# First-layer modulation rewritten: all weight strips resident, work split over three engines, and phase semaphores cleared by range

A Trainium2 kernel in raw Bass, reviewed for correctness before it was run.

## The reference

~~~python
import math
import jax
import jax.numpy as jnp
from jax import lax
import numpy as np
D_MODEL = 1024
BATCH = 1
SEQ = 1024
DEPTH = 4
F32 = jnp.float32
GRID_W = 64
CTX_LEN = 256
N_MIXERS = 3
N_LAYERS_RWKV = (DEPTH + 2) // 3
N_LAYERS_NA = (DEPTH + 1) // 3
N_LAYERS_S5 = DEPTH // 3
D_INNER = D_MODEL
NORM_EPS = 1e-6
RWKV_HEAD_DIM = 64
RWKV_HEADS = D_INNER // RWKV_HEAD_DIM
RWKV_DECAY_LORA = 64
RWKV_ICLR_LORA = 64
RWKV_GN_EPS = 64e-5
RWKV_N_MIX = 6
NA_HEAD_DIM = 64
NA_HEADS = D_INNER // NA_HEAD_DIM
NA_KH_MAX = 8
NA_KW = 16
S5_GROUP = 16
S5_GROUPS = D_INNER // S5_GROUP
S5_STATE = 64
S5_DT_MIN = 1e-3
S5_DT_MAX = 1e-1
kernel_name = "hybrid_rwkv7_natten_s5_prefix_block"
def _rms_norm(x, g):
    xf = x.astype(F32)
    y = xf * lax.rsqrt(jnp.mean(xf * xf, axis=-1, keepdims=True) + NORM_EPS)
    return (y * g.astype(F32)).astype(x.dtype)
def _head_rms(x, g):
    xf = x.astype(F32)
    y = xf * lax.rsqrt(jnp.mean(xf * xf, axis=-1, keepdims=True) + NORM_EPS)
    return (y * g.astype(F32)).astype(x.dtype)
def _head_l2norm(x, n_heads):
    xf = x.astype(F32).reshape(x.shape[:-1] + (n_heads, -1))
    n = jnp.sqrt(jnp.sum(xf * xf, axis=-1, keepdims=True))
    return (xf / jnp.maximum(n, 1e-12)).reshape(x.shape)
def _centred_shift(h):
    prev = jnp.pad(h[:, :-1], ((0, 0), (1, 0), (0, 0)))
    nxt = jnp.pad(h[:, 1:], ((0, 0), (0, 1), (0, 0)))
    return 0.5 * (prev + nxt)
def _seg_flip(a, n_ctx, axis):
    a_c, a_l = jnp.split(a, [n_ctx], axis=axis)
    return jnp.concatenate([jnp.flip(a_c, axis), jnp.flip(a_l, axis)], axis=axis)
def _rwkv7_step(state, inp):
    r, w, k, v, kk, a = inp
    sa = jnp.einsum("dbhvk,dbhk->dbhv", state, kk)
    state = (state * w[..., None, :] - sa[..., None] * (kk * a)[..., None, :]
             + v[..., None] * k[..., None, :])
    return state, jnp.einsum("dbhvk,dbhk->dbhv", state, r)
def _complex_affine_combine(e1, e2):
    a1r, a1i, b1r, b1i = e1
    a2r, a2i, b2r, b2i = e2
    return (a2r * a1r - a2i * a1i,
            a2r * a1i + a2i * a1r,
            a2r * b1r - a2i * b1i + b2r,
            a2r * b1i + a2i * b1r + b2i)
def _rwkv7_mixer(hc, hx, mu, w_rkvg, w0, w1, w2, a0, a1, a2, k_k, k_a, r_k,
                 ln_w, ln_b, w_out, need_ctx):
    dt = hx.dtype
    n_ctx = hc.shape[1]
    h = jnp.concatenate([hc, hx], axis=1)
    bsz, t_all, _ = h.shape
    xx = jnp.concatenate([_centred_shift(hc), _centred_shift(hx)], axis=1) - h
    xs = h[None] + xx[None] * mu[:, None, None, :]
    r, k, v, g = jnp.einsum("nbtd,nde->nbte", xs[:4], w_rkvg)
    dec_lora = jnp.einsum("sbtr,sre->sbte",
                          jnp.tanh(jnp.einsum("btd,sdr->sbtr", xs[4], w1)), w2)
    w_log = -jax.nn.softplus(-(w0[:, None, None, :] + dec_lora).astype(F32)) - 0.5
    decay = jnp.exp(-jnp.exp(w_log))
    iclr = jax.nn.sigmoid((a0[:, None, None, :] + jnp.einsum(
        "sbtr,sre->sbte", jnp.einsum("btd,sdr->sbtr", xs[5], a1), a2)).astype(F32))
    kk = _head_l2norm(k * k_k, RWKV_HEADS)
    k_dir = k.astype(F32)[None] * (1.0 + (iclr - 1.0) * k_a.astype(F32))
    def to_scan(a):
        a = jnp.stack([a[0], _seg_flip(a[1], n_ctx, 1)]).astype(F32)
        return a.reshape(2, bsz, t_all, RWKV_HEADS, RWKV_HEAD_DIM).transpose(2, 0, 1, 3, 4)
    def shared(a):
        return to_scan(jnp.stack([a, a]))
    s0 = jnp.zeros((2, bsz, RWKV_HEADS, RWKV_HEAD_DIM, RWKV_HEAD_DIM), F32)
    _, y = lax.scan(_rwkv7_step, s0, (shared(r), to_scan(decay), to_scan(k_dir),
                                      shared(v), shared(kk), to_scan(iclr)))
    y = y.transpose(1, 2, 0, 3, 4)
    y = y[0] + _seg_flip(y[1], n_ctx, 1)
    if not need_ctx:
        y, r, k, v, g = (a[:, n_ctx:] for a in (y, r, k, v, g))
    def heads(a):
        return a.astype(F32).reshape(a.shape[0], a.shape[1], RWKV_HEADS, RWKV_HEAD_DIM)
    mean = jnp.mean(y, axis=-1, keepdims=True)
    var = jnp.mean(jnp.square(y - mean), axis=-1, keepdims=True)
    yn = ((y - mean) * lax.rsqrt(var + RWKV_GN_EPS)
          * ln_w.astype(F32).reshape(RWKV_HEADS, RWKV_HEAD_DIM)
          + ln_b.astype(F32).reshape(RWKV_HEADS, RWKV_HEAD_DIM))
    bonus = jnp.sum(heads(r) * heads(k) * r_k.astype(F32), axis=-1, keepdims=True) * heads(v)
    o = (yn + bonus).reshape(bsz, -1, D_INNER) * jax.nn.silu(g.astype(F32))
    o = o.astype(dt) @ w_out
    if need_ctx:
        return o[:, :n_ctx], o[:, n_ctx:]
    return None, o
def _na_mixer(hc, hx, w_in, q_g, k_g, rpb, w_out, need_ctx):
    dt = hx.dtype
    bsz, n_lat, _ = hx.shape
    n_ctx = hc.shape[1]
    rows = n_lat // GRID_W
    kh = min(NA_KH_MAX, rows)
    n_nb = kh * NA_KW
    scale = NA_HEAD_DIM ** -0.5
    def project(h):
        q, k, v, z = jnp.split(h @ w_in, 4, axis=-1)
        split = lambda a: a.reshape(a.shape[0], a.shape[1], NA_HEADS, NA_HEAD_DIM)
        return _head_rms(split(q), q_g), _head_rms(split(k), k_g), split(v), z
    qc, kc, vc, zc = project(hc)
    qx, kx, vx, zx = project(hx)
    kc_h = kc.transpose(0, 2, 1, 3)
    vc_h = vc.transpose(0, 2, 1, 3)
    grid = lambda a: a.reshape(bsz, rows, GRID_W, NA_HEADS, NA_HEAD_DIM).transpose(0, 3, 1, 2, 4)
    qg, kg, vg = grid(qx), grid(kx), grid(vx)
    row_start = jnp.clip(jnp.arange(rows) - kh // 2, 0, rows - kh)
    cols = jnp.arange(GRID_W)
    col_idx = (jnp.clip(cols - NA_KW // 2, 0, GRID_W - NA_KW)[:, None]
               + jnp.arange(NA_KW)[None, :])
    rpb_cols = rpb[:, :, col_idx - cols[:, None] + NA_KW - 1].astype(F32)
    def row_block(i):
        r0 = row_start[i]
        qi = lax.dynamic_index_in_dim(qg, i, axis=2, keepdims=False)
        k_nb = lax.dynamic_slice_in_dim(kg, r0, kh, axis=2)[:, :, :, col_idx]
        v_nb = lax.dynamic_slice_in_dim(vg, r0, kh, axis=2)[:, :, :, col_idx]
        bias = jnp.take(rpb_cols, r0 + jnp.arange(kh) - i + NA_KH_MAX - 1,
                        axis=1).transpose(0, 2, 1, 3)
        s_nb = jnp.einsum("bhqd,bhrqcd->bhqrc", qi, k_nb).astype(F32) * scale + bias[None]
        s_ctx = jnp.einsum("bhqd,bhld->bhql", qi, kc_h).astype(F32) * scale
        p = jax.nn.softmax(jnp.concatenate(
            [s_nb.reshape(bsz, NA_HEADS, GRID_W, n_nb), s_ctx], axis=-1), axis=-1).astype(dt)
        p_nb = p[..., :n_nb].reshape(bsz, NA_HEADS, GRID_W, kh, NA_KW)
        return (jnp.einsum("bhqrc,bhrqcd->bhqd", p_nb, v_nb)
                + jnp.einsum("bhql,bhld->bhqd", p[..., n_nb:], vc_h))
    o_x = lax.map(row_block, jnp.arange(rows))
    o_x = o_x.transpose(1, 0, 3, 2, 4).reshape(bsz, n_lat, D_INNER)
    out_x = (o_x * jax.nn.silu(zx)) @ w_out
    if not need_ctx:
        return None, out_x
    qc_h = qc.transpose(0, 2, 1, 3)
    p_c = jax.nn.softmax(jnp.einsum("bhqd,bhkd->bhqk", qc_h, kc_h).astype(F32) * scale,
                         axis=-1).astype(dt)
    o_c = jnp.einsum("bhqk,bhkd->bhqd", p_c, vc_h).transpose(0, 2, 1, 3).reshape(bsz, n_ctx, D_INNER)
    return (o_c * jax.nn.silu(zc)) @ w_out, out_x
def _s5_mixer(hc, hx, w_in, lam_re, lam_im, log_dt, b_re, b_im, c_re, c_im, d_skip,
              w_glu, b_glu, w_out, need_ctx):
    dt = hx.dtype
    n_ctx = hc.shape[1]
    h = jnp.concatenate([hc, hx], axis=1)
    bsz, t_all, _ = h.shape
    u, z = jnp.split(h @ w_in, 2, axis=-1)
    u_t = jnp.swapaxes(u.astype(F32).reshape(bsz, t_all, S5_GROUPS, S5_GROUP), 0, 1)
    br, bi = b_re.astype(F32), b_im.astype(F32)
    cr, ci = c_re.astype(F32), c_im.astype(F32)
    y = jnp.zeros_like(u_t)
    for s in range(2):
        lr, li = lam_re[s].astype(F32), lam_im[s].astype(F32)
        step = jnp.exp(log_dt[s].astype(F32))[:, None]
        mag = jnp.exp(lr * step)
        ar, ai = mag * jnp.cos(li * step), mag * jnp.sin(li * step)
        den = lr * lr + li * li
        qr = ((ar - 1.0) * lr + ai * li) / den
        qi = (ai * lr - (ar - 1.0) * li) / den
        bbr = qr[..., None] * br - qi[..., None] * bi
        bbi = qr[..., None] * bi + qi[..., None] * br
        u_s = u_t if s == 0 else _seg_flip(u_t, n_ctx, 0)
        bu_r = jnp.einsum("gpc,tbgc->tbgp", bbr, u_s)
        bu_i = jnp.einsum("gpc,tbgc->tbgp", bbi, u_s)
        a_shape = (t_all, 1, S5_GROUPS, S5_STATE)
        _, _, xr, xi = lax.associative_scan(
            _complex_affine_combine,
            (jnp.broadcast_to(ar, a_shape), jnp.broadcast_to(ai, a_shape), bu_r, bu_i), axis=0)
        y_s = jnp.einsum("gcp,tbgp->tbgc", cr, xr) - jnp.einsum("gcp,tbgp->tbgc", ci, xi)
        y = y + (y_s if s == 0 else _seg_flip(y_s, n_ctx, 0))
    y = jnp.swapaxes(y, 0, 1).reshape(bsz, t_all, D_INNER) + d_skip.astype(F32) * u.astype(F32)
    if not need_ctx:
        y, z = y[:, n_ctx:], z[:, n_ctx:]
    y = jax.nn.gelu(y).astype(dt)
    y = y * jax.nn.sigmoid(y @ w_glu + b_glu)
    o = (y * jax.nn.silu(z)) @ w_out
    if need_ctx:
        return o[:, :n_ctx], o[:, n_ctx:]
    return None, o
def setup_inputs(seed: int = 0) -> dict:
    key = jax.random.key(seed)
    keys = iter(jax.random.split(key, 64))
    nrm = lambda shape, s: jax.random.normal(next(keys), shape, F32) * s
    D, E = D_MODEL, D_INNER
    na, nb, nc = N_LAYERS_RWKV, N_LAYERS_NA, N_LAYERS_S5
    inp = {}
    inp["x"] = nrm((BATCH, SEQ, D), 1.0)
    inp["c"] = nrm((BATCH, D), 1.0)
    inp["ctx"] = nrm((BATCH, CTX_LEN, D), 1.0)
    inp["c_ctx"] = nrm((D,), 1.0)
    inp["norm_g"] = 1.0 + nrm((DEPTH, D), 0.02)
    inp["w_mod"] = nrm((DEPTH, D, 3 * D), 0.5 * D ** -0.5)
    inp["b_mod"] = nrm((DEPTH, 3 * D), 0.02)
    inp["rwkv_mu"] = jax.random.uniform(next(keys), (na, RWKV_N_MIX, D), F32)
    inp["rwkv_w_rkvg"] = nrm((na, 4, D, E), D ** -0.5)
    ramp = -6.0 + 5.0 * jnp.linspace(0.0, 1.0, E, dtype=F32)
    inp["rwkv_w0"] = ramp[None, None, :] + nrm((na, 2, E), 0.1)
    inp["rwkv_w1"] = nrm((na, 2, D, RWKV_DECAY_LORA), D ** -0.5)
    inp["rwkv_w2"] = nrm((na, 2, RWKV_DECAY_LORA, E), 0.1 * RWKV_DECAY_LORA ** -0.5)
    inp["rwkv_a0"] = nrm((na, 2, E), 0.1)
    inp["rwkv_a1"] = nrm((na, 2, D, RWKV_ICLR_LORA), D ** -0.5)
    inp["rwkv_a2"] = nrm((na, 2, RWKV_ICLR_LORA, E), 0.1 * RWKV_ICLR_LORA ** -0.5)
    inp["rwkv_k_k"] = 0.85 + nrm((na, E), 0.02)
    inp["rwkv_k_a"] = 1.0 + nrm((na, E), 0.02)
    inp["rwkv_r_k"] = nrm((na, RWKV_HEADS, RWKV_HEAD_DIM), 0.1)
    inp["rwkv_ln_w"] = 1.0 + nrm((na, E), 0.02)
    inp["rwkv_ln_b"] = nrm((na, E), 0.02)
    inp["rwkv_w_out"] = nrm((na, E, D), E ** -0.5)
    inp["na_w_in"] = nrm((nb, D, 4 * E), D ** -0.5)
    inp["na_q_g"] = 1.0 + nrm((nb, NA_HEAD_DIM), 0.02)
    inp["na_k_g"] = 1.0 + nrm((nb, NA_HEAD_DIM), 0.02)
    inp["na_rpb"] = nrm((nb, NA_HEADS, 2 * NA_KH_MAX - 1, 2 * NA_KW - 1), 0.1)
    inp["na_w_out"] = nrm((nb, E, D), E ** -0.5)
    inp["s5_w_in"] = nrm((nc, D, 2 * E), D ** -0.5)
    inp["s5_lam_re"] = -0.5 + nrm((nc, 2, S5_GROUPS, S5_STATE), 0.01)
    inp["s5_lam_im"] = (math.pi * jnp.arange(S5_STATE, dtype=F32))[None, None, None, :] + nrm(
        (nc, 2, S5_GROUPS, S5_STATE), 0.01)
    inp["s5_log_dt"] = jax.random.uniform(next(keys), (nc, 2, S5_GROUPS), F32,
                                          math.log(S5_DT_MIN), math.log(S5_DT_MAX))
    inp["s5_b_re"] = nrm((nc, S5_GROUPS, S5_STATE, S5_GROUP), (2 * S5_GROUP) ** -0.5)
    inp["s5_b_im"] = nrm((nc, S5_GROUPS, S5_STATE, S5_GROUP), (2 * S5_GROUP) ** -0.5)
    inp["s5_c_re"] = nrm((nc, S5_GROUPS, S5_GROUP, S5_STATE), S5_STATE ** -0.5)
    inp["s5_c_im"] = nrm((nc, S5_GROUPS, S5_GROUP, S5_STATE), S5_STATE ** -0.5)
    inp["s5_d"] = nrm((nc, E), 0.5)
    inp["s5_w_glu"] = nrm((nc, E, E), E ** -0.5)
    inp["s5_b_glu"] = nrm((nc, E), 0.02)
    inp["s5_w_out"] = nrm((nc, E, D), E ** -0.5)
    return inp
def reference(x, c, ctx, c_ctx, norm_g, w_mod, b_mod,
              rwkv_mu, rwkv_w_rkvg, rwkv_w0, rwkv_w1, rwkv_w2, rwkv_a0, rwkv_a1, rwkv_a2,
              rwkv_k_k, rwkv_k_a, rwkv_r_k, rwkv_ln_w, rwkv_ln_b, rwkv_w_out,
              na_w_in, na_q_g, na_k_g, na_rpb, na_w_out,
              s5_w_in, s5_lam_re, s5_lam_im, s5_log_dt, s5_b_re, s5_b_im, s5_c_re, s5_c_im,
              s5_d, s5_w_glu, s5_b_glu, s5_w_out):
    dt = x.dtype
    silu_c = jax.nn.silu(c.astype(F32))
    silu_cc = jax.nn.silu(c_ctx.astype(F32))
    for i in range(DEPTH):
        kind, j = i % N_MIXERS, i // N_MIXERS
        need_ctx = i < DEPTH - 1
        wm, bm = w_mod[i].astype(F32), b_mod[i].astype(F32)
        mod_x = (silu_c @ wm + bm).astype(dt)
        mod_c = (silu_cc @ wm + bm).astype(dt)
        shift_x, scale_x, gate_x = jnp.split(mod_x[:, None, :], 3, axis=-1)
        shift_c, scale_c, gate_c = jnp.split(mod_c, 3, axis=-1)
        hx = _rms_norm(x, norm_g[i]) * (1.0 + scale_x) + shift_x
        hc = _rms_norm(ctx, norm_g[i]) * (1.0 + scale_c) + shift_c
        if kind == 0:
            oc, ox = _rwkv7_mixer(hc, hx, rwkv_mu[j], rwkv_w_rkvg[j], rwkv_w0[j], rwkv_w1[j],
                                  rwkv_w2[j], rwkv_a0[j], rwkv_a1[j], rwkv_a2[j], rwkv_k_k[j],
                                  rwkv_k_a[j], rwkv_r_k[j], rwkv_ln_w[j], rwkv_ln_b[j],
                                  rwkv_w_out[j], need_ctx)
        elif kind == 1:
            oc, ox = _na_mixer(hc, hx, na_w_in[j], na_q_g[j], na_k_g[j], na_rpb[j],
                               na_w_out[j], need_ctx)
        else:
            oc, ox = _s5_mixer(hc, hx, s5_w_in[j], s5_lam_re[j], s5_lam_im[j], s5_log_dt[j],
                               s5_b_re[j], s5_b_im[j], s5_c_re[j], s5_c_im[j], s5_d[j],
                               s5_w_glu[j], s5_b_glu[j], s5_w_out[j], need_ctx)
        x = x + gate_x * ox
        if need_ctx:
            ctx = ctx + gate_c * oc
    return x
_drawn_inputs = setup_inputs
def setup_inputs(seed=0):
    import zlib
    import numpy as np
    out = dict(_drawn_inputs(seed))
    spreads = {}
    factors = {'norm_g': 6.587,
     'b_mod': 2.731,
     'rwkv_w1': 8.0,
     'rwkv_w2': 8.0,
     'rwkv_a0': 22.873,
     'rwkv_a1': 7.574,
     'rwkv_a2': 7.522,
     'rwkv_k_k': 47.648,
     'rwkv_k_a': 50.04,
     'rwkv_ln_w': 64.0,
     'rwkv_ln_b': 64.0,
     'na_q_g': 21.951,
     'na_k_g': 8.0,
     'na_rpb': 40.288,
     's5_lam_re': 64.0,
     's5_lam_im': 37.024,
     's5_log_dt': 50.512,
     's5_b_re': 54.064,
     's5_b_im': 52.728,
     's5_c_re': 51.64,
     's5_c_im': 51.856,
     's5_w_glu': 8.0,
     's5_b_glu': 200.0}
    for name, (base, spread) in spreads.items():
        noise = np.random.default_rng([zlib.crc32(name.encode()), seed]).standard_normal(out[name].shape)
        drawn = base * np.exp(spread * noise) if base else spread * noise
        out[name] = jnp.asarray(drawn.astype(out[name].dtype))
    for name, factor in factors.items():
        out[name] = (out[name] * factor).astype(out[name].dtype)
    return out
~~~

## The kernel before

This version passed the check below.

Parts that the change does not touch are left out, as marked.

~~~python
import numpy as np
import concourse.bass as bass
from concourse import mybir
from contextlib import ExitStack
F32 = mybir.dt.float32
I32 = mybir.dt.int32
ALU = mybir.AluOpType
ACT = mybir.ActivationFunctionType
AXX = mybir.AxisListType.X
D = 1024
P = 128
MODS = 3 * D // P
KT = D // P
NCTX, NLAT = 256, 1024
T = NCTX + NLAT
SEGS = [(0, NCTX), (NCTX, T)]
BANK = 512
CHUNKS = [(0, 512), (512, 1024), (1024, T)]
EPS = 1e-6
GN_EPS = 64e-5
DECAY = float(np.exp(-0.5))
C = 64
NCH = T // C
W = 128
NPAR = 15
(P_MU, P_W0, P_A0, P_KK, P_KA, P_RK, P_LNW, P_LNB) = (0, 6, 8, 10, 11, 12, 13, 14)
class Arena:
    def __init__(self, tensor, cols):
        self.tensor, self.cols, self.at = tensor, cols, 0
    def take(self, *shape):
        n = int(np.prod(shape))
        assert self.at + n <= self.cols, f"arena: {self.at} + {n} > {self.cols}"
        v = self.tensor[:, self.at:self.at + n]
        self.at += n
        if len(shape) == 2:
            v = v.rearrange("p (a b) -> p a b", b=shape[1])
        if len(shape) == 3:
            v = v.rearrange("p (a b c) -> p a b c", b=shape[1], c=shape[2])
        if len(shape) == 4:
            v = v.rearrange("p (a b c d) -> p a b c d", b=shape[1], c=shape[2], d=shape[3])
        return v
class Phase:
    def __init__(self, nc):
        self.nc, self.sems, self.credits, self.stack = nc, [], [], ExitStack()
    def __enter__(self):
        return self
    def semaphore(self, name, credit=0):
        self.sems.append(self.stack.enter_context(self.nc.semaphore(name)))
        if credit:
            self.credits.append((self.sems[-1], credit))
        return self.sems[-1]
    def block(self):
        for s, credit in self.credits:
            self.nc.gpsimd.sem_inc(s, credit)
        self.region = self.nc.Block()
        return self.region.__enter__()
    def __exit__(self, *error):
        self.region.__exit__(*error)
        if error[0] is None:
            for s in self.sems:
                self.nc.gpsimd.sem_clear(s)
        self.stack.__exit__(*error)
class Ctx:
    pass
def hold(k, eng):
    eng.sem_inc(k.held, 1)
def flat(v):
    return v.rearrange("p a b -> p (a b)")
def dram_tile(ap, i):
    return ap[bass.ds(i, 1)].rearrange("o p c -> (o p) c")
def load_constants(nc, loads):
    with Phase(nc) as es:
        loaded = es.semaphore("constants_loaded")
        block = es.block()
        @block.sync
        def _(sp):
            for dst, src in loads:
                sp.dma_start(dst, src).then_inc(loaded, 16)
            sp.wait_ge(loaded, 16 * len(loads))
def scale_ready(nc, k, l):
    for s in range(2):
        sc = k.mod[:, l * MODS + KT:l * MODS + 2 * KT, s]
        nc.vector.scalar_tensor_tensor(sc, sc, 1.0, k.norm_g[:, l * KT:(l + 1) * KT], ALU.add, ALU.mult)
class HiddenModulation:
    def __init__(self, nc, k, es, layer, m):
        self.nc, self.k, self.layer, self.m = nc, k, layer, m
        self.turns = MODS // m
        self.strips = k.arena.take(m, KT * P)
        self.first, self.part, self.acc = k.arena.take(4, P), k.arena.take(2, P), k.arena.take(m, P)
        self.w_in, self.mm, self.ev = es.semaphore("hm_w_in"), es.semaphore("hm_mm", 1), es.semaphore("hm_ev", 1)
        self.weighted = es.semaphore("hm_weighted")
    def sync_part(self, sp, i):
        sp.wait_ge(self.mm, i + 1)
        for q in range(self.m):
            sp.dma_start(self.strips[:, q, :],
                         dram_tile(self.k.w_mod, i * self.m + (self.layer * MODS + q))).then_inc(self.w_in, 16)
    def pool_part(self, pool, i):
        def times(out, strip, c, s):
            n = out.shape[1]
            self.nc.gpsimd.tensor_tensor(out, strip[:, c:c + n, :], self.k.cond[:, c:c + n, s:s + 1].to_broadcast([P, n, P]), ALU.mult)
        def plus(out, a, b):
            self.nc.gpsimd.tensor_tensor(out, a, b, ALU.add)
        pool.wait_ge(self.w_in, i * (16 * self.m) + 16 * self.m)
        hold(self.k, pool)
        for q in range(self.m):
            w = self.strips[:, q, :].rearrange("p (c o) -> p c o", o=P)
            times(self.first, w, 0, 0)
            times(self.part, w, 4, 0)
            pool.drain()
            plus(self.first[:, 0:2, :], self.first[:, 0:2, :], self.part)
            pool.drain()
            times(self.part, w, 6, 0)
            pool.drain()
            plus(self.first[:, 2:4, :], self.first[:, 2:4, :], self.part)
            times(w[:, 0:4, :], w, 0, 1)
            times(w[:, 4:8, :], w, 4, 1)
            pool.drain()
            plus(self.first[:, 0:2, :], self.first[:, 0:2, :], self.first[:, 2:4, :])
            plus(w[:, 0:4, :], w[:, 0:4, :], w[:, 4:8, :])
            pool.drain()
            plus(self.acc[:, q, :], self.first[:, 0, :], self.first[:, 1, :])
            plus(w[:, 0:2, :], w[:, 0:2, :], w[:, 2:4, :])
            pool.drain()
            plus(w[:, 0, :], w[:, 0, :], w[:, 1, :])
        pool.drain().then_inc(self.weighted, 1)
    def tensor_part(self, pe, i):
        pe.wait_ge(self.weighted, i + 1)
        pe.wait_ge(self.ev, i + 1)
        for q in range(self.m):
            for s, sums in enumerate((self.acc[:, q, :], self.strips[:, q, 0:P])):
                last = self.nc.tensor.matmul(self.k.ps[:, 6, 2 * q + s:2 * q + s + 1], sums, self.k.ones[:, 0:1], start=True, stop=True)
        last.then_inc(self.mm, 1)
    def vector_part(self, dve, i):
        dve.wait_ge(self.mm, i + 2)
        hold(self.k, dve)
        at = bass.ds(i * self.m + self.layer * MODS, self.m)
        self.nc.vector.tensor_tensor(self.k.mod[:, at, :], self.k.ps[:, 6, 0:2 * self.m].rearrange("p (q s) -> p q s", s=2),
                                     self.k.b_mod[:, at].unsqueeze(2).to_broadcast([P, self.m, 2]), ALU.add)
        dve.drain().then_inc(self.ev, 1)
    def vector_end(self, dve):
        scale_ready(self.nc, self.k, self.layer)
def modulation(nc, k, mark, layer):
    k.arena.at = mark
    strips = k.arena.take(4, KT * P)
    cond = k.cond
    sig = k.arena.take(KT, 2)
    n_iter = MODS // 4
    with Phase(nc) as es:
        sem = lambda n, credit=0: es.semaphore(n, credit)
        cond_in, sig_done, cond_done = sem("cond_in"), sem("sig_done"), sem("cond_done")
        w_in = [sem(f"mod_w_in{u}") for u in range(4)]
        mm_done = [sem(f"mod_mm_done{u}", 1) for u in range(4)]
        ev_done = [sem(f"mod_ev_done{u}", 1) for u in range(4)]
        block = es.block()
        @block.sync
        def _(sp):
            sp.dma_start(cond, k.cond_d.rearrange("p (a b) -> p a b", b=2)).then_inc(cond_in, 16)
            with sp.Fori(0, n_iter) as i:
                for u in range(4):
                    sp.wait_ge(mm_done[u], i + 1)
                    sp.dma_start(strips[:, u, :], dram_tile(k.w_mod, i * 4 + (layer * MODS + u))).then_inc(w_in[u], 16)
        @block.scalar
        def _(act):
            act.wait_ge(cond_in, 16)
            nc.scalar.activation(sig, cond, ACT.Sigmoid).then_inc(sig_done, 1)
        @block.vector
        def _(dve):
            dve.wait_ge(sig_done, 1)
            nc.vector.tensor_tensor(cond, cond, sig, ALU.mult).then_inc(cond_done, 1)
            with dve.Fori(0, n_iter) as i:
                for u in range(4):
                    dve.wait_ge(mm_done[u], i + 2)
                    nc.vector.tensor_scalar(k.mod[:, bass.ds(i * 4 + (layer * MODS + u), 1), :].rearrange("p a b -> p (a b)"),
                                            k.ps[:, u, 0:2], k.b_mod[:, bass.ds(i * 4 + (layer * MODS + u), 1)], None,
                                            ALU.add).then_inc(ev_done[u], 1)
            dve.drain()
            scale_ready(nc, k, layer)
        @block.tensor
        def _(pe):
            pe.wait_ge(cond_done, 1)
            with pe.Fori(0, n_iter) as i:
                for u in range(4):
                    pe.wait_ge(w_in[u], i * 16 + 16)
                    pe.wait_ge(ev_done[u], i + 1)
                    for c in range(KT):
                        last = nc.tensor.matmul(k.ps[:, u, 0:2], strips[:, u, c * P:(c + 1) * P], cond[:, c, :],
                                                start=(c == 0), stop=(c == KT - 1))
                    last.then_inc(mm_done[u], 1)
NORM_FILL = {0: 154, 3: 72}
def norm(nc, k, layer, h, src):
    sq = k.arena.take(2, T)
    rstd = k.arena.take(T)
    with Phase(nc) as es:
        sem = lambda n: es.semaphore(n)
        x_in = [sem(f"x_in{c}") for c in range(KT)]
        sq_done, mm_done, ms_done, root_done = sem("sq_done"), sem("ss_mm"), sem("ms_done"), sem("root_done")
        scaled, final = sem("scaled"), sem("final")
        block = es.block()
        @block.sync
        def _(sp):
            for c in range(KT):
                sp.dma_start(h[:, c, :], src[c]).then_inc(x_in[c], 16)
        @block.scalar
        def _(act):
            for c in range(KT):
                act.wait_ge(x_in[c], 16)
                if c >= 2:
                    act.wait_ge(mm_done, c - 1)
                nc.scalar.activation(sq[:, c % 2, :], h[:, c, :], ACT.Square).then_inc(sq_done, 1)
            act.wait_ge(ms_done, 1)
            nc.scalar.activation(rstd, rstd, ACT.Sqrt).then_inc(root_done, 1)
            for c in range(KT):
                act.wait_ge(scaled, c + 1)
                for s, (a, b) in enumerate(SEGS):
                    nc.scalar.activation(h[:, c, a:b], h[:, c, a:b], ACT.Identity,
                                         bias=k.mod[:, layer * MODS + c, s:s + 1],
                                         scale=k.mod[:, layer * MODS + 8 + c, s:s + 1]).then_inc(final, 1)
        @block.tensor
        def _(pe):
            for c in range(KT):
                pe.wait_ge(sq_done, c + 1)
                for n, (a, b) in enumerate(CHUNKS):
                    last = nc.tensor.matmul(k.ps[:, n, 0:b - a], k.ones, sq[:, c % 2, a:b],
                                            start=(c == 0), stop=(c == KT - 1))
                last.then_inc(mm_done, 1)
            for _ in range(NORM_FILL.get(layer, 0)):
                hold(k, pe)
        @block.vector
        def _(dve):
            dve.wait_ge(mm_done, KT)
            nc.vector.tensor_scalar(rstd, k.psf[:, 0:T], 1.0 / D, EPS, ALU.mult, ALU.add).then_inc(ms_done, 1)
            dve.wait_ge(root_done, 1)
            nc.vector.reciprocal(rstd, rstd)
            dve.drain()
            for c in range(KT):
                nc.vector.tensor_tensor(h[:, c, :], h[:, c, :], rstd, ALU.mult).then_inc(scaled, 1)
def strip_matmuls(nc, k, u, w, src, chunks=CHUNKS):
    for n, (a, b) in enumerate(chunks):
        for c in range(KT):
            last = nc.tensor.matmul(k.ps[:, 3 * u + n, 0:b - a], w[:, c * P:(c + 1) * P], src[:, c, a:b],
                                    start=(c == 0), stop=(c == KT - 1))
    return last
def token_sums(nc, k, bank, src):
    for n in range(T // P):
        last = nc.tensor.matmul(k.ps[:, bank, 2 * n:2 * n + 2], src[:, n * P:(n + 1) * P], k.head_ones[:, 0::64],
                                start=True, stop=True)
    return last
def widen(nc, wide, small):
    return nc.vector.tensor_copy(wide.rearrange("p (a b) -> p a b", b=64), small.unsqueeze(2).to_broadcast([P, 2 * T // P, 64]))
def spread(nc, k, bank, wide):
    for n in range(T // P):
        last = nc.tensor.transpose(k.psf[:, bank * BANK + n * P:bank * BANK + (n + 1) * P], wide[:, n * P:(n + 1) * P], k.ident)
    return last
def acc(k, u):
    return k.psf[:, 3 * u * BANK:3 * u * BANK + T]
def dense_to_dram(nc, k, h, weights, n_strips, dst, mod_layer, chunked=False):
    strips, stage = k.arena.take(2, KT * P), k.arena.take(2, T)
    n = n_strips // 2
    per_turn = -(-MODS // n)
    turns = MODS // per_turn if mod_layer < k.depth else 0
    with Phase(nc) as es:
        sem = lambda n, credit=0: es.semaphore(n, credit)
        w_in = [sem(f"w_in{u}") for u in range(2)]
        mm_done = [sem(f"mm_done{u}", 1) for u in range(2)]
        ev_done = [sem(f"ev_done{u}", 1) for u in range(2)]
        stored = [sem(f"stored{u}", 16) for u in range(2)]
        if turns:
            hidden = HiddenModulation(nc, k, es, mod_layer, per_turn)
        def in_turns(eng, turn):
            if turns:
                with eng.Fori(0, turns) as i:
                    turn(i, True)
            if turns < n:
                with eng.Fori(turns, n) as i:
                    turn(i, False)
        block = es.block()
        @block.sync
        def _(sp):
            def turn(i, mod):
                for u in range(2):
                    sp.wait_ge(mm_done[u], i + 1)
                    sp.dma_start(strips[:, u, :], dram_tile(weights, i * 2 + u)).then_inc(w_in[u], 16)
                if mod:
                    hidden.sync_part(sp, i)
            in_turns(sp, turn)
        @block.tensor
        def _(pe):
            def turn(i, mod):
                for u in range(2):
                    pe.wait_ge(w_in[u], i * 16 + 16)
                    pe.wait_ge(ev_done[u], i + 1)
                    strip_matmuls(nc, k, u, strips[:, u, :], h).then_inc(mm_done[u], 1)
                if mod:
                    hidden.tensor_part(pe, i)
            in_turns(pe, turn)
# ... lines 296 to 306 left out
        def _(act):
            with act.Fori(0, n_strips // 2) as i:
                for u in range(2):
# ... lines 310 to 312 left out
                    if chunked:
                        out = out.rearrange("p (s j) -> p j s", s=S)
                        in_ = in_.rearrange("p (j s) -> p j s", s=S)
                    nc.scalar.copy(out, in_).then_inc(ev_done[u], 1)
                    act.wait_ge(ev_done[u], i + 2)
                    act.dma_start(dram_tile(dst, i * 2 + u), stage[:, u, :]).then_inc(stored[u], 16)
            for u in range(2):
                act.wait_ge(stored[u], n_strips // 2 * 16 + 16)
def dense_residual(nc, k, layer, o, weights, src, dst, chunked=False):
# ... lines 322 to 326 left out
    with Phase(nc) as es:
        sem = lambda n, credit=0: es.semaphore(n, credit)
# ... lines 329 to 335 left out
        def _(sp):
            with sp.Fori(0, n) as i:
                for u in range(2):
                    sp.wait_ge(mm_done[u], i + 1)
                    sp.dma_start(strips[:, u, :], dram_tile(weights, i * 2 + u)).then_inc(w_in[u], 16)
                    sp.wait_ge(ev_done[u], i + 1)
                    sp.dma_start(xin[:, u, first:T], dram_tile(src, i * 2 + u)[:, first:T]).then_inc(x_in[u], 16)
        @block.tensor
        def _(pe):
            with pe.Fori(0, n) as i:
                for u in range(2):
                    pe.wait_ge(w_in[u], i * 16 + 16)
                    pe.wait_ge(ev_done[u], i + 1)
                    strip_matmuls(nc, k, u, strips[:, u, :], o, chunks).then_inc(mm_done[u], 1)
        @block.vector
        def _(dve):
            with dve.Fori(0, n) as i:
                for u in range(2):
# ... lines 354 to 356 left out
                    for s, (a, b) in list(enumerate(SEGS))[int(latents):]:
# ... lines 358 to 362 left out
                        last = nc.vector.scalar_tensor_tensor(out, prod, gate, x, ALU.mult, ALU.add)
                    last.then_inc(ev_done[u], 1)
        @block.scalar
        def _(act):
            with act.Fori(0, n) as i:
                for u in range(2):
                    act.wait_ge(ev_done[u], i + 2)
                    act.dma_start(dram_tile(dst, i * 2 + u), stage[:, u, first:T]).then_inc(stored[u], 16)
            for u in range(2):
                act.wait_ge(stored[u], n * 16 + 16)
GRID, ROWS, KH, KW = 64, NLAT // 64, 8, 16
NA_BIAS = 15 * GRID
# ... lines 375 to 380 left out
def na_project(nc, k, h, mod_layer):
# ... lines 382 to 385 left out
    V, SC, PE = nc.vector, nc.scalar, nc.tensor
# ... lines 387 to 389 left out
    with Phase(nc) as es:
        sem = lambda n, credit=0: es.semaphore("np_" + n, credit)
# ... lines 392 to 399 left out
        def _(sp):
            for c in range(KT):
                sp.dma_start(w_v[:, c, :], k.A["na_w_v"][c]).then_inc(wv_in, 16)
            with sp.Fori(0, KT // 2) as pair:
                for s, (b, kind) in enumerate(order):
                    sp.wait_ge(mm_done[s % 2], pair * 3 + (s // 2 + 1))
                    sp.dma_start(strips_[:, s % 2, :], dram_tile(k.A["na_w_in"], pair * 2 + (b + kind * KT))).then_inc(w_in[s % 2], 16)
                    if s == 1:
                        hidden.sync_part(sp, pair)
        @block.tensor
        def _(pe):
# ... lines 411 to 416 left out
            with pe.Fori(0, KT // 2) as pair:
                sums = 0
                for s, (b, kind) in enumerate(order):
                    pe.wait_ge(w_in[s % 2], pair * 48 + (s // 2 * 16 + 16))
                    if s in (1, 4):
                        pe.wait_ge(z_gated, pair * 2 + s // 4 + 1)
                    else:
                        pe.wait_ge(root, pair * 4 + (1, None, 2, 3, None, 4)[s])
                    chunk(s, 0)
                    if s and order[s - 1][1] < 2:
                        sums += 1
                        pe.wait_ge(raw_ready, pair * 4 + sums)
                        for n, (a, b) in enumerate(CHUNKS):
                            last = PE.matmul(k.ps[:, 3 * ((s - 1) % 2) + n, 0:b - a], k.head_ones, sq[:, a:b], start=True, stop=True)
# ... lines 431 to 445 left out
        def _(act):
            with act.Fori(0, KT // 2) as pair:
                q = z = 0
                for s, (b, kind) in enumerate(order):
# ... lines 450 to 461 left out
                    else:
                        act.wait_ge(z_gated, pair * 2 + (z + 1))
                    act.dma_start(dram_tile(k.proj, pair * 2 + (b + kind * KT)), stage[:, s % 2, :]).then_inc(stored[s % 2], 16)
            for g, (n, half) in enumerate(groups):
                act.wait_ge(v_mm, g + 1)
# ... lines 467 to 501 left out
def na_attention(nc, k, o):
# ... lines 503 to 510 left out
    NU, NPAIR, LAT = len(units), len(units) // 2, ROWS // 2
    V, SC, PE = nc.vector, nc.scalar, nc.tensor
    HP = [slice(0, 64), slice(64, 128)]
# ... lines 514 to 519 left out
    with Phase(nc) as es:
        sem = lambda n, credit=0: es.semaphore("na_" + n, credit)
# ... lines 522 to 527 left out
        def _(sp):
            with sp.Fori(0, KT // 2) as pair:
                for b in range(2):
                    e = pair * 2 + b
                    sp.wait_ge(tile_done, e + 1)
                    for n, kind in enumerate((0, 1, 3)):
                        sp.dma_start(raws[b][:, n, :], dram_tile(k.proj, e + kind * KT)).then_inc(tile_in[b], 16)
                    sp.dma_start(biases[b][:, 0, :], dram_tile(k.na_bias, e)).then_inc(tile_in[b], 16)
                    for hh in range(2):
                        sp.dma_start(biases[b][HP[1 - hh], 1, :], k.na_bias[bass.ds(e, 1), HP[hh], :].rearrange("o p c -> (o p) c")).then_inc(tile_in[b], 16)
                    v = k.vd[bass.ds(e, 1)].rearrange("o t c -> (o t) c")
                    sp.dma_start(values[b][0], v.rearrange("(n p) c -> p n c", p=P)).then_inc(tile_in[b], 16)
                    sp.dma_start(values[b][1], v[NCTX + GRID:NCTX + GRID + 7 * P].rearrange("(n p) c -> p n c", p=P)).then_inc(tile_in[b], 16)
        @block.tensor
        def _(pe):
            def tile(pair, b):
# ... lines 544 to 560 left out
                def grid_scores(i):
# ... lines 562 to 565 left out
                    hold(k, pe)
                    scores(i, lambda u: slice(units[u][1], units[u][1] + 512), nb_bank).then_inc(snb_mm, 1)
                def ctx_scores(i):
                    if i >= NPAIR:
# ... lines 570 to 572 left out
                    hold(k, pe)
                    scores(i, lambda u: slice(0, NCTX), ctx_bank).then_inc(sctx_mm, 1)
                def turn(u):
                    if u >= NU:
# ... lines 577 to 666 left out
        def _(dve):
            V.memset(zeros, 0.0)
            dve.drain()
            def tile(pair, b):
# ... lines 671 to 698 left out
                def normalise(u):
# ... lines 700 to 705 left out
                    dve.drain()
                    V.tensor_scalar(osb[:, u % 2, :], k.ps[:, 7, 0:GRID], sm[:, u % 4, :], None, ALU.mult).then_inc(o_div, 1)
                def gate(u):
                    if u < 0:
# ... lines 710 to 735 left out
S = 8
NJ = T // S
JC = NCTX // S
G, GP, NS = 64, 32, 64
TWO_PI = 2 * np.pi
PI_A, PI_B = 6.28125, float(np.float32(TWO_PI - 6.28125) // 2 ** -21 * 2 ** -21)
PI_C = float(TWO_PI - PI_A - PI_B)
def s5_discretise(nc, k, s5):
    take = k.arena.take
    N = 2 * GP
# ... lines 746 to 749 left out
    V = nc.vector
    with Phase(nc) as es:
        sem = lambda n: es.semaphore(n)
# ... lines 753 to 857 left out
def s5_matrices(nc, k, s5, u_d):
# ... lines 859 to 866 left out
    V, SC = nc.vector, nc.scalar
    with Phase(nc) as es:
        sem = lambda n, credit=0: es.semaphore(n, credit)
# ... lines 870 to 883 left out
        def _(sp):
# ... lines 885 to 888 left out
            for d in range(2):
                side = s5.kd[d][:, :, :, d * P:(d + 1) * P]
                sp.dma_start(side.rearrange("q h c l -> (q h c) l").rearrange("(a b) l -> b a l", b=P),
                             zero.unsqueeze(1).to_broadcast([P, GP * 2 * 16 // P, P])).then_inc(zero_out, 16)
            with sp.Fori(0, GP // 2) as i:
                for u in range(2):
                    sp.wait_ge(ca_ready[u], i + 1)
                    sp.dma_start(dram_tile(s5.cad, i * 2 + u), ca[:, u].rearrange("p a b -> p (a b)")).then_inc(ca_out[u], 16)
                    sp.wait_ge(k_ev[u], i + 2)
                    for d in range(2):
# ... lines 899 to 1050 left out
def s5_scan(nc, k, s5):
    term = [k.arena.take(4, GP) for _ in range(2)]
    sw = [k.arena.take(2, GP) for _ in range(2)]
    V = nc.vector
    with Phase(nc) as es:
        t_in = es.semaphore("s5_toeplitz_in")
        products, carried, state = ([es.semaphore(f"s5_scan_{n}{d}") for d in range(2)] for n in ("products", "carried", "state"))
# ... lines 1058 to 1087 left out
def s5_outputs(nc, k, s5, yd):
# ... lines 1089 to 1093 left out
    V, SC = nc.vector, nc.scalar
    with Phase(nc) as es:
        sem = lambda n, credit=0: es.semaphore(n, credit)
# ... lines 1097 to 1105 left out
        def _(sp):
            with sp.Fori(0, GP // 2) as i:
                for u in range(2):
                    sp.wait_ge(y_mm[u], i + 1)
                    sp.dma_start(cas[:, u, :], dram_tile(s5.cad, i * 2 + u)).then_inc(ca_in[u], 16)
        @block.vector
        def _(dve):
            with dve.Fori(0, GP // 2) as i:
                for u in range(2):
                    gp = i * 2 + u
                    dve.wait_ge(y_mm[u], i + 1)
                    V.tensor_tensor(tsum[:, u, :], s5.T[:, 0, bass.ds(gp * 2, 2), :].rearrange("p a b -> p (a b)"),
                                    s5.T[:, 1, bass.ds(gp * 2, 2), :].rearrange("p a b -> p (a b)"), ALU.add).then_inc(t_ready[u], 1)
                for u in range(2):
                    gp = i * 2 + u
# ... lines 1121 to 1128 left out
        def _(act):
            with act.Fori(0, GP // 2) as i:
# ... lines 1131 to 1138 left out
                for u in range(2):
                    act.wait_ge(y_ev[u], i + 2)
                    SC.activation(yst[:, u], yst[:, u], ACT.Gelu_apprx_tanh).then_inc(y_act[u], 1)
                    act.wait_ge(y_act[u], i + 1)
                    act.dma_start(dram_tile(yd, i * 2 + u), yst[:, u].rearrange("p g j -> p (g j)")).then_inc(y_out[u], 16)
            for u in range(2):
                act.wait_ge(y_out[u], 16 * GP // 2 + 16)
# ... lines 1146 to 1163 left out
def s5_glu(nc, k, y, o, weights, z_d, yd):
    strips_, zt, sg, g = (k.arena.take(2, KT * P), k.arena.take(2, T), k.arena.take(2, T), k.arena.take(2, T))
    V, SC = nc.vector, nc.scalar
    with Phase(nc) as es:
        sem = lambda n, credit=0: es.semaphore(n, credit)
# ... lines 1169 to 1176 left out
        def _(sp):
# ... lines 1178 to 1180 left out
            with sp.Fori(0, KT // 2) as i:
                for u in range(2):
                    sp.wait_ge(mm_done[u], i + 1)
                    sp.dma_start(strips_[:, u, :], dram_tile(weights, i * 2 + u)).then_inc(w_in[u], 16)
                    sp.wait_ge(gated[u], i + 1)
                    sp.dma_start(zt[:, u, :], dram_tile(z_d, i * 2 + (KT + u))).then_inc(z_in[u], 16)
        @block.tensor
        def _(pe):
            pe.wait_ge(y_in, 16 * G)
            hold(k, pe)
            with pe.Fori(0, KT // 2) as i:
                for u in range(2):
                    pe.wait_ge(w_in[u], i * 16 + 16)
                    pe.wait_ge(sig[u], i + 1)
                    strip_matmuls(nc, k, u, strips_[:, u, :], y).then_inc(mm_done[u], 1)
        @block.scalar
        def _(act):
            with act.Fori(0, KT // 2) as i:
                for u in range(2):
# ... lines 1200 to 1202 left out
                    act.wait_ge(mm_done[u], i + 2)
                    SC.activation(sg[:, u, :], acc(k, u), ACT.Sigmoid, bias=k.b_glu[:, bass.ds(i * 2 + u, 1)]).then_inc(sig[u], 1)
        @block.vector
        def _(dve):
            dve.wait_ge(y_in, 16 * G)
            with dve.Fori(0, KT // 2) as i:
                for u in range(2):
                    dve.wait_ge(sig[u], i + 2)
                    dst = o[:, bass.ds(i * 2 + u, 1), :].rearrange("p a b -> p (a b)")
                    V.tensor_tensor(zt[:, u, :], zt[:, u, :], g[:, u, :], ALU.mult)
# ... lines 1213 to 1215 left out
def s5_layer(nc, k, l, src, dst):
# ... lines 1217 to 1224 left out
    N = 2 * GP
# ... lines 1226 to 1251 left out
def rwkv_project(nc, k, j, h, hid, mod_layer):
# ... lines 1253 to 1255 left out
    V = nc.vector
    with Phase(nc) as es:
        sem = lambda n, credit=0: es.semaphore("rp_" + n, credit)
# ... lines 1259 to 1266 left out
        def _(sp):
            def turn(i):
                for u in range(2):
                    sp.wait_ge(mm_done[u], i + 1)
                    sp.dma_start(strips_[:, u, :], dram_tile(k.A["rw_w"], i * 2 + (34 * j + u))).then_inc(w_in[u], 16)
            turns = hidden.turns if hidden else 0
            if hidden:
# ... lines 1274 to 1309 left out
        def _(pe):
            for n in range(4):
                pe.wait_ge(xs_ready, n + 1)
                with pe.Fori(0, 4) as i:
                    for u in range(2):
                        pe.wait_ge(w_in[u], i * 16 + (64 * n + 16))
                        pe.wait_ge(ev_done[u], i + 4 * n + 1)
                        strip_matmuls(nc, k, u, strips_[:, u, :], xs[n % 2]).then_inc(mm_done[u], 1)
                    if hidden and n < 3:
                        hidden.tensor_part(pe, i + 4 * n)
            for u in range(2):
                pe.wait_ge(xs_ready, 5 + u)
                pe.wait_ge(w_in[u], 17 * 16)
                pe.wait_ge(ev_done[u], 16 + 1)
                strip_matmuls(nc, k, u, strips_[:, u, :], xs[u]).then_inc(mm_done[u], 1)
        @block.scalar
        def _(act):
            with act.Fori(0, 16) as i:
                for u in range(2):
                    act.wait_ge(mm_done[u], i + 2)
                    act.wait_ge(stored[u], i * 16 + 16)
                    nc.scalar.copy(stage[:, u, :], acc(k, u)).then_inc(ev_done[u], 1)
                    act.wait_ge(ev_done[u], i + 2)
                    act.dma_start(dram_tile(k.proj, i * 2 + u), stage[:, u, :]).then_inc(stored[u], 16)
            act.wait_ge(mm_done[0], 17 + 1)
            nc.scalar.activation(hid[:, 0, :], acc(k, 0), ACT.Tanh)
# ... lines 1336 to 1339 left out
KK_, R_, KH_, BH_ = range(4)
W2 = 2 * W
NW2 = T // W2
M = 8 * C
STEPS_BACK = [c for s in ((0, NCTX // C), (NCTX // C, NCH)) for c in reversed(range(*s))]
def rwkv_recur(nc, k, j, o, hid):
# ... lines 1346 to 1350 left out
    QT = sg
# ... lines 1352 to 1356 left out
    BF = take(2, M)
# ... lines 1358 to 1360 left out
    V, SC, PE, GP_ = nc.vector, nc.scalar, nc.tensor, nc.gpsimd
    r_, k_, v_, g_ = (rkvg[:, n, :] for n in range(4))
    HP = [slice(0, 64), slice(64, 128)]
# ... lines 1364 to 1378 left out
    with Phase(nc) as es:
        sem = lambda n, credit=0: es.semaphore("rw_" + n, credit)
# ... lines 1381 to 1405 left out
        def _(sp):
            def first_loads(e, off):
                for n in (1, 0):
                    sp.dma_start(rkvg[:, n, :], dram_tile(k.proj, e + (n * KT + off))).then_inc(tile_in, 16)
                sp.dma_start(w2t, dram_tile(k.A["rw_w2"], e + (KT * j + off)).rearrange("p (a b) -> p a b", b=P)).then_inc(tile_in, 16)
                sp.dma_start(par, dram_tile(k.A["rw_par"], e + (KT * j + off))).then_inc(tile_in, 16)
            def last_loads(e):
                sp.wait_ge(tile_done, e + 1)
                for n in (2, 3):
                    sp.dma_start(rkvg[:, n, :], dram_tile(k.proj, e + n * KT)).then_inc(vg_in, 16)
            first_loads(0, 0)
            with sp.Fori(0, KT - 1) as e:
# ... lines 1418 to 1422 left out
        def _(pe):
# ... lines 1424 to 1485 left out
            def window(it, late):
# ... lines 1487 to 1535 left out
                hold(k, pe)
                product(low[0], F, None, 3).then_inc(di_mm, 1)
                pe.wait_ge(m3_ev, it + 1)
                for n, kind in enumerate((KH_, BH_)):
# ... lines 1540 to 1729 left out
        def _(pool):
# ... lines 1731 to 1735 left out
            with pool.Fori(0, KT) as e:
                def cols(n):
                    return slice(n * W2, (n + 1) * W2)
                def betas(n):
# ... lines 1740 to 1744 left out
                    hold(k, pool)
                    GP_.tensor_tensor(tmq[:, 2:4, :], ic[:, n], kkn[:, cols(n)].unsqueeze(1).to_broadcast([P, 2, W2]), ALU.mult).then_inc(betas_ready, 1)
                    GP_.tensor_scalar(flat(tmq[:, 0:2, :]), flat(ic[:, n]), -1.0, par[:, P_KA:P_KA + 1], ALU.add, ALU.mult)
                    pool.drain()
# ... lines 1749 to 1753 left out
                def keep_v(n):
# ... lines 1755 to 1758 left out
                    hold(k, pool)
                    GP_.tensor_copy(v_win, v_[:, cols(n)]).then_inc(v_kept, 1)
                def keep_r(n):
                    pool.wait_ge(ops_ready, e * NW2 + (n + 1))
# ... lines 1763 to 1771 left out
                def sum_m3(n):
                    pool.wait_ge(m3_ev, e * NW2 + (n + 1))
                    hold(k, pool)
                    m3 = M3.rearrange("p (q d c) -> p q d c", d=2, c=C)
                    GP_.tensor_tensor(m3[:, :, 0, :], m3[:, :, 0, :], m3[:, :, 1, :], ALU.add).then_inc(m3_summed, 1)
                betas(0)
                keys(0)
# ... lines 1779 to 1792 left out
        def _(dve):
            with dve.Fori(0, KT) as e:
                dve.wait_ge(tile_in, e * 64 + 64)
                V.tensor_scalar(kkn, k_, par[:, P_KK:P_KK + 1], None, ALU.mult).then_inc(kk_in, 1)
                def sums(n):
                    if n:
                        dve.wait_ge(decays, e * NW2 + n)
# ... lines 1800 to 1860 left out
                def window(n):
# ... lines 1862 to 1889 left out
                    dve.wait_ge(zt_mm, it)
                    V.tensor_scalar(wide(B1), low[1], -1.0, None, ALU.mult).then_inc(zt_ev, 1)
                    dve.wait_ge(z2t_ev, it)
                    hold(k, dve)
# ... lines 1894 to 1900 left out
                    dve.wait_ge(gh_mm, it)
                    V.tensor_scalar(flat(RH[:, 4:8, :]), bank[5], -1.0, None, ALU.mult).then_inc(gh1_ev, 1)
                dve.wait_ge(norm_spread, e + 1)
                V.tensor_tensor(kkn, kkn, k.psf[:, 0:T], ALU.mult)
# ... lines 1905 to 1978 left out
def program(nc, A, out, layers, depth):
    k = Ctx()
    k.depth, k.n_mod = depth, depth * MODS
    with ExitStack() as es:
        cols = (nc.sbuf_bytes_remaining - 64) // 4
        arena_t = es.enter_context(nc.sbuf_tensor("arena", [P, cols], F32))
        k.arena = Arena(arena_t, cols)
        k.ps = es.enter_context(nc.psum_tensor("ps", [P, 8, BANK], F32))
        k.held = es.enter_context(nc.semaphore("waits_held"))
# ... lines 1988 to 1998 left out
        xres = [nc.dram_tensor(f"xres{i}", (KT, P, T), F32, kind="Internal").ap() for i in range(depth)]
        proj = nc.dram_tensor("proj", (32, P, T), F32, kind="Internal").ap()
        k.proj = proj
        k.vd = nc.dram_tensor("na_values", (KT, T, P), F32, kind="Internal").ap()
        k.kd = nc.dram_tensor("s5_kernel", (2, GP, 2, 16, 2 * P), F32, kind="Internal").ap()
        k.cad = nc.dram_tensor("s5_out_rows", (GP, P, 4 * P), F32, kind="Internal").ap()
        k.yd = nc.dram_tensor("s5_y", (GP, P, 2 * NJ), F32, kind="Internal").ap()
# ... lines 2006 to 2009 left out
        for l in layers:
# ... lines 2011 to 2026 left out
            src = dst
def strips(w):
    e = w.shape[1] // P
    return w.reshape(KT, P, e, P).transpose(2, 1, 0, 3).reshape(e, P, KT * P)
def by_channel(v):
    return v.reshape(-1, KT, P).transpose(2, 0, 1).reshape(P, -1)
def layout(inp):
    I = {n: np.asarray(v) for n, v in inp.items()}
    A = {}
# ... lines 2036 to 2048 left out
    A["na_g"] = np.stack([np.tile(I["na_q_g"][0], 2), np.tile(I["na_k_g"][0], 2)], -1)
# ... lines 2050 to 2080 left out
    A["seq_mask"] = np.tile((np.arange(2 * W) % C != 0).astype(np.float32), (P, 1))
    A["eye2"] = np.tile(np.eye(C, dtype=np.float32), (2, 1))
# ... lines 2083 to 2090 left out
    A["s5_dsk"] = np.tile(I["s5_d"][0].reshape(G, 16).T, (S, 1))
    return {n: np.ascontiguousarray(a, dtype=np.float32) for n, a in A.items()}
DEPTH = 4
def kernel(**inputs):
# ... lines 2095 to 2098 left out
    A = {n: nc.dram_tensor(n, a.shape, F32, kind="ExternalInput").ap() for n, a in arrays.items()}
    out = nc.dram_tensor("out", (KT, P, NLAT), F32, kind="ExternalOutput").ap()
# ... lines 2101 to 2105 left out
~~~

## The change

The modulation of the first layer has nothing to hide behind, so it should run at the pace of its weight loads. All 24 strips get their own buffer and their own load semaphore. Fourteen strips go straight through the tensor engine; six are weighted and folded on the vector engine and four on GpSimd, leaving a one-column matmul against ones for each sum. Phases also clear their semaphores in contiguous runs rather than one by one, and the padding count in `norm` is retuned for the new instruction stream.

~~~diff
--- before.py
+++ after.py
@@ -56,10 +56,13 @@
         return self.region.__enter__()
     def __exit__(self, *error):
         self.region.__exit__(*error)
         if error[0] is None:
-            for s in self.sems:
-                self.nc.gpsimd.sem_clear(s)
+            nums = sorted(s.num for s in self.sems)
+            starts = [n for n in nums if n - 1 not in nums]
+            ends = [n + 1 for n in nums if n + 1 not in nums]
+            for a, b in zip(starts, ends):
+                self.nc.gpsimd.sem_clear(range(a, b))
         self.stack.__exit__(*error)
 class Ctx:
     pass
 def hold(k, eng):
@@ -140,54 +143,87 @@
     def vector_end(self, dve):
         scale_ready(self.nc, self.k, self.layer)
 def modulation(nc, k, mark, layer):
     k.arena.at = mark
-    strips = k.arena.take(4, KT * P)
-    cond = k.cond
-    sig = k.arena.take(KT, 2)
-    n_iter = MODS // 4
+    take = k.arena.take
+    strips = take(MODS, KT * P)
+    cond, sig = k.cond, take(KT, 2)
+    v_prod, p_prod = take(2, KT * P), take(2, KT * P)
+    sums = take(MODS, 2, P)
+    V, GP_ = nc.vector, nc.gpsimd
+    on_vector = [q for q in range(MODS) if q % 4 == 1]
+    on_pool = [q for q in range(MODS) if q % 6 == 0]
+    on_array = [q for q in range(MODS) if q % 4 != 1 and q % 6]
+    def weigh(eng, sync, prod, q):
+        p4 = prod.rearrange("p s (c o) -> p s c o", o=P)
+        w = strips[:, q, :].rearrange("p (c o) -> p c o", o=P)
+        for s in range(2):
+            eng.tensor_tensor(p4[:, s], w, cond[:, :, s:s + 1].to_broadcast([P, KT, P]), ALU.mult)
+        sync.drain()
+        for n in (4, 2):
+            eng.tensor_tensor(p4[:, :, 0:n], p4[:, :, 0:n], p4[:, :, n:2 * n], ALU.add)
+            sync.drain()
+        return eng.tensor_tensor(sums[:, q], p4[:, :, 0], p4[:, :, 1], ALU.add)
     with Phase(nc) as es:
         sem = lambda n, credit=0: es.semaphore(n, credit)
         cond_in, sig_done, cond_done = sem("cond_in"), sem("sig_done"), sem("cond_done")
-        w_in = [sem(f"mod_w_in{u}") for u in range(4)]
-        mm_done = [sem(f"mod_mm_done{u}", 1) for u in range(4)]
-        ev_done = [sem(f"mod_ev_done{u}", 1) for u in range(4)]
+        w_in = [sem(f"mod_w_in{q}") for q in range(MODS)]
+        v_weighed, p_weighed, mm_done = sem("mod_v_weighed"), sem("mod_p_weighed"), sem("mod_mm_done")
         block = es.block()
         @block.sync
         def _(sp):
             sp.dma_start(cond, k.cond_d.rearrange("p (a b) -> p a b", b=2)).then_inc(cond_in, 16)
-            with sp.Fori(0, n_iter) as i:
-                for u in range(4):
-                    sp.wait_ge(mm_done[u], i + 1)
-                    sp.dma_start(strips[:, u, :], dram_tile(k.w_mod, i * 4 + (layer * MODS + u))).then_inc(w_in[u], 16)
+            for q in range(MODS):
+                sp.dma_start(strips[:, q, :], k.w_mod[layer * MODS + q]).then_inc(w_in[q], 16)
         @block.scalar
         def _(act):
             act.wait_ge(cond_in, 16)
             nc.scalar.activation(sig, cond, ACT.Sigmoid).then_inc(sig_done, 1)
+        @block.gpsimd
+        def _(pool):
+            pool.wait_ge(cond_done, 1)
+            for q in on_pool:
+                pool.wait_ge(w_in[q], 16)
+                weigh(GP_, pool, p_prod, q).then_inc(p_weighed, 1)
+                pool.drain()
         @block.vector
         def _(dve):
             dve.wait_ge(sig_done, 1)
-            nc.vector.tensor_tensor(cond, cond, sig, ALU.mult).then_inc(cond_done, 1)
-            with dve.Fori(0, n_iter) as i:
-                for u in range(4):
-                    dve.wait_ge(mm_done[u], i + 2)
-                    nc.vector.tensor_scalar(k.mod[:, bass.ds(i * 4 + (layer * MODS + u), 1), :].rearrange("p a b -> p (a b)"),
-                                            k.ps[:, u, 0:2], k.b_mod[:, bass.ds(i * 4 + (layer * MODS + u), 1)], None,
-                                            ALU.add).then_inc(ev_done[u], 1)
+            V.tensor_tensor(cond, cond, sig, ALU.mult).then_inc(cond_done, 1)
+            dve.drain()
+            for q in on_vector:
+                dve.wait_ge(w_in[q], 16)
+                weigh(V, dve, v_prod, q).then_inc(v_weighed, 1)
+                dve.drain()
+            at = slice(layer * MODS, (layer + 1) * MODS)
+            dve.wait_ge(mm_done, 1)
+            V.tensor_tensor(k.mod[:, at, :], k.ps[:, 0, 0:2 * MODS].rearrange("p (q s) -> p q s", s=2),
+                            k.b_mod[:, at].unsqueeze(2).to_broadcast([P, MODS, 2]), ALU.add)
             dve.drain()
             scale_ready(nc, k, layer)
         @block.tensor
         def _(pe):
+            def direct(q):
+                pe.wait_ge(w_in[q], 16)
+                for c in range(KT):
+                    last = nc.tensor.matmul(k.ps[:, 0, 2 * q:2 * q + 2], strips[:, q, c * P:(c + 1) * P], cond[:, c, :],
+                                            start=(c == 0), stop=(c == KT - 1))
+                return last
+            def summed(q):
+                for s in range(2):
+                    last = nc.tensor.matmul(k.ps[:, 0, 2 * q + s:2 * q + s + 1], sums[:, q, s, :], k.ones[:, 0:1], start=True, stop=True)
+                return last
             pe.wait_ge(cond_done, 1)
-            with pe.Fori(0, n_iter) as i:
-                for u in range(4):
-                    pe.wait_ge(w_in[u], i * 16 + 16)
-                    pe.wait_ge(ev_done[u], i + 1)
-                    for c in range(KT):
-                        last = nc.tensor.matmul(k.ps[:, u, 0:2], strips[:, u, c * P:(c + 1) * P], cond[:, c, :],
-                                                start=(c == 0), stop=(c == KT - 1))
-                    last.then_inc(mm_done[u], 1)
-NORM_FILL = {0: 154, 3: 72}
+            for q in on_array:
+                direct(q)
+            for n, q in enumerate(on_vector):
+                pe.wait_ge(v_weighed, n + 1)
+                summed(q)
+            for n, q in enumerate(on_pool):
+                pe.wait_ge(p_weighed, n + 1)
+                last = summed(q)
+            last.then_inc(mm_done, 1)
+NORM_FILL = {0: 18, 3: 72}
 def norm(nc, k, layer, h, src):
     sq = k.arena.take(2, T)
     rstd = k.arena.take(T)
     with Phase(nc) as es:
~~~

## The check

The check is the build for the chip, then a run in the instruction-level simulator with its race detector on. The run must end, and the outputs must be finite and agree with the reference within bounds. The ways it can end:

A. it passes
B. a data race: two accesses to the same memory (SBUF, PSUM or DRAM) that nothing orders, a PSUM bank conflict among them
C. a semaphore race: a wait that different increments can meet, or an increment or clear that is not ordered with a wait and can change what the wait sees
D. deadlock or hang: instructions wait on each other for ever, whether the build finds the cycle, the simulator stops, or the run times out
E. NaN or inf turns up in an output or on the way
F. wrong values: finite, but they differ from the reference by more than the check allows
G. a read of memory that was never written or still holds another tile's data, or an access out of bounds
H. the build refuses the kernel: no space, an operand or instruction that the hardware rules do not allow, or a check of the builder such as low-precision accumulation
I. the chip stops the program with an error

## The review, before the run

**Arena space.** `strips` takes 24·1024 floats, the two product buffers 2·2·1024, `sums` 24·2·128 and `sig` 16. That is 34,832 floats, about 136 KiB per partition, starting at `mark`. The SBUF page of the Trainium skill puts usable space near 208 KiB. The constants below `mark` look like under a thousand floats, so it should fit. `mark` itself is set in left-out lines; if it lay above two 40 KiB activations, the assert in `take` would fire.

**Strip coverage.** `on_vector` is 1, 5, 9, 13, 17, 21. `on_pool` is 0, 6, 12, 18. The first set is odd and the second even, so they are disjoint. `on_array` is the other 14. Each of the 24 strips is handled once, so all 48 columns of bank 0 are written before the vector engine reads them.

**Loads.** Each strip has its own slot and its own `w_in[q]`, raised once by 16. Exactly one engine waits for 16 before reading it. No slot is reused within the phase, and every load has been waited on before the block ends.

**`cond`.** ScalarE waits for `cond_in`, and the vector engine waits for `sig_done` and multiplies in place. GpSimd and the tensor engine both wait for the single `cond_done`. The vector engine's own later reads follow `dve.drain()`.

**`weigh`.** The two products write disjoint halves of `prod`. A drain follows them and each fold. The folds take 8 to 4, 4 to 2, and 2 to 1 into `sums[:, q]`; the in-place output covers exactly the first input. The drain after each `weigh` protects `prod` from the next strip's products. `v_prod` and `p_prod` are separate, and the `sums` rows of the two engines do not overlap.

**Counts.** `v_weighed` rises six times, by one engine in order, against waits 1 to 6. `p_weighed` rises four times against 1 to 4. `mm_done` rises once, on the last matmul, against a wait for 1. The vector engine finishes all weighing before it waits for `mm_done`, and neither it nor GpSimd waits on the tensor engine earlier, so there is no cycle.

**PSUM.** Each `direct` group issues its eight matmuls before another group starts. A later `start=True` clears written-bits over the bank but leaves data, as the PSUM page of the Trainium skill states. No group is resumed after another opens. `token_sums` and `HiddenModulation` already put many started groups in one bank. Only the tensor engine touches bank 0 until `dve.wait_ge(mm_done, 1)`.

**Indices and shapes.** `direct` contracts chunk `c` of the strip with `cond[:, c, :]`. `weigh` sums the same products over `c`, and the ones column sums over partitions, so both give output channel by stream. The final add reads columns as `(q s)`, matching `2 * q + s`. The operands of the folds 8 to 4 and 4 to 2 have three free dimensions, of which the inner two are contiguous. `k.w_mod[layer * MODS + q]` is the same tile that `dram_tile` selected. `k.ones` is assumed loaded with the other constants; `norm` uses it right after.

**Numerics.** Everything stays fp32 with a changed summation order, as `HiddenModulation` already does for other layers.

**Range clear.** `starts` and `ends` are both sorted and pair up one run at a time, so `range(a, b)` covers exactly the phase's own numbers. The clear stays on GpSimd, after the block's exit and before the next phase's credits, as before. What is not visible is whether `sem_clear` takes a `range` and orders it like a single clear. This line deserves the least trust, because every phase passes through it.

**`NORM_FILL`.** The padding only raises `k.held`, on which no visible line waits. Fewer raises change timing only.

Chances: A 0.87, B 0.02, C 0.03, D 0.01, E 0.01, F 0.01, G 0.01, H 0.04, I 0.00.

Forecast: A.

## The result

The version passed the check. It also gave the right result on a Trainium2 chip.

## Why

The version passed and was right on the chip. The points below are read from the code, and each slip named is not run.

**One engine per strip.** Odd strips 1, 5, 9, 13, 17, 21 go to the vector engine, and 0, 6, 12, 18 go to GpSimd. The condition `q % 4 != 1 and q % 6` leaves the other 14 for direct matmuls. The three lists cover all 24 strips once. A hand-written third list that missed a strip would leave two columns of bank 0 unwritten, and the final add reads all 48.

**Loads.** Each strip has its own slot and its own `w_in[q]`, which rises once by 16. `wait_ge(w_in[q], 16)` therefore means that this strip has landed, and no slot needs a release. One semaphore shared by several loads in flight would not say which strip had arrived.

**Product buffers.** `v_prod` and `p_prod` are each reused for every strip of their engine. Inside `weigh`, `sync.drain()` separates products from folds and one fold from the next. The drain after each `weigh` keeps the next strip's products from overwriting chunks that the last add still reads. Without that last drain, no drain or semaphore would order the two.

**Sums to the tensor engine.** Each engine raises its own counter on the add that writes `sums[:, q]`, and the tensor engine waits for `n + 1` in the same list order. A single counter raised by both engines would let either engine's add satisfy a wait meant for the other.

**Bank 0.** All 24 strips put their results in one bank. In `direct`, the loop over `c` is innermost, so a group's eight matmuls finish issuing before another group starts. With `c` outermost, on the chip each new `start=True` would clear the bank's written-bits under the open groups, and their next matmuls would overwrite partial sums with no error.

**The one increment.** `mm_done` rises only on the last matmul, yet the vector engine then reads all 48 columns. This is sound because matmuls complete in program order, as the page "TensorE: Matmul & The Clock Gate" of the Trainium skill states. Raised after the `on_vector` loop instead, it would let the vector engine read bank 0 before the last eight one-column matmuls had written it.

**No cycle.** In the vector engine's program the six `weigh` calls come before `dve.wait_ge(mm_done, 1)`. In the tensor engine's program the waits on `v_weighed` and `p_weighed` come before the increment of `mm_done`. GpSimd waits only on `cond_done` and loads. With the `mm_done` wait placed ahead of the weighing loop, the vector engine and the tensor engine would wait on each other for ever.

**Range clear.** `nums` is sorted, so the i-th start belongs to the i-th end. Unsorted numbers such as 7, 3, 4 would give starts 7, 3 and ends 8, 5, which still pair. The order 7, 4, 3 gives ends 8, 5 too, but 4, 7, 3 would give starts 7, 3 with ends 5, 8. The second range would then clear 5 and 6, which belong to nobody in the phase. The pass shows that the builder accepts a `range` and that the clears suffice here.

**Not settled.** What the count in `NORM_FILL` serves is not shown; the run shows only that 18 passes. The value of `mark` is in lines left out, so the room left in the arena is known only to be enough. No timing is shown, so neither the split of strips nor the clear by range is shown to be faster.

## On a chip

The simulator pass alone would leave open whether the order and timing of the three engines on silicon give the same values. The result states one thing about that, a right output on a Trainium2 chip, which rests on that statement alone. Nothing shown covers repeated runs or speed.

## The review in hindsight

The forecast was right. What decided it was counting each semaphore against its waits, together with the step "neither it nor GpSimd waits on the tensor engine earlier, so there is no cycle", and the check that "No group is resumed after another opens" in bank 0.

One step was left open. The review says that `mm_done` rises once on the last matmul, but it does not say why the earlier matmuls must have finished writing by then. That rests on matmuls completing in program order.

The place named as least trustworthy, `sem_clear` given a `range`, could not be closed from the visible code. Keeping it as a small chance for refusal or a semaphore race was fair, and it held. The space check was likewise an estimate, because the lines that set `mark` are left out.

## What to carry to other kernels

When one loop's work is split over several engines, write out the index lists and check that they are disjoint and cover everything the final read touches. Where either producer's increment could satisfy a wait meant for the other, give each producer its own counter. Where one increment on the last instruction stands for many, check that it is attached to an engine instruction and that those instructions complete in program order, as matmuls do, or that it is on or behind an explicit drain. When many accumulation groups that each begin with `start=True` share a PSUM bank and quadrant, check that each group is issued whole before the next one starts. When single clears become ranges, check that the numbers are sorted and that gaps between runs are left alone.
